# A change to a kernel

A Trainium2 kernel in raw Bass. Each change is traced through the code before it is run; then its result is given, and at the end why.

## The inputs

From the reference program:

~~~python
D_MODEL = 1024
BATCH = 1
SEQ = 256
DEPTH = 1
N_META = 16
CHUNK = 64
N_PAD = CHUNK - N_META
GLA_HEADS = 4
GLA_DK = 128
GLA_DV = 256
GLA_KEY = GLA_HEADS * GLA_DK
GLA_VAL = GLA_HEADS * GLA_DV
GATE_RANK = 16
GATE_TAU = 16.0
SSM_WIDTH = D_MODEL
SSM_GROUP = 16
SSM_GROUPS = SSM_WIDTH // SSM_GROUP
SSM_STATE = 64
D_FF = 4 * D_MODEL
EPS = 1e-6
Q_END = GLA_KEY
K_END = Q_END + GLA_KEY
V_END = K_END + GLA_VAL
R_END = V_END + GLA_VAL
A_END = R_END + GATE_RANK
U_END = A_END + SSM_WIDTH
G1_END = U_END + D_MODEL
IN_WIDTH = G1_END + D_MODEL
MEM_LEN = 256
M_HEADS = 4
M_DV = D_MODEL // 8
M_DQK = M_DV // 2
M_CONV = 4
M_CHUNK = 64
A_HEADS = 8
A_KV_HEADS = 2
A_DH = 64
WINDOW = 128
A_BLOCK = 128
X_HEADS = 4
X_DH = D_MODEL // X_HEADS
P_HEADS = 8
P_NKEYS = 128
P_EXPERTS = P_NKEYS * P_NKEYS
P_KEY_DIM = 128
P_TOPK = 16
P_TOKEN_BLOCK = 128
P_IN = sum(IN_SIZES)
MIX_WIDTH = M_HEADS * M_DV + A_HEADS * A_DH
_drawn_inputs = setup_inputs
def setup_inputs(seed=0):
    out = dict(first_inputs(seed))
    for name, value in second_inputs(seed + 1).items():
        if name != "x":
            out[name + "_2"] = value
    return out
def setup_inputs(seed=0):
    import zlib
    import numpy as np
    out = dict(_drawn_inputs(seed))
    spreads = {}
    factors = {'a_re': 8.0,
     'b_re': 3.515,
     'b_im': 3.522,
     'c_re': 3.534,
     'c_im': 3.562,
     'b_glu': 4.306,
     'g_mix_2': 7.583,
     'conv_b_2': 8.0,
     'b_igate_2': 200.0,
     'g_mhead_2': 8.0,
     'sinks_2': 8.0,
     'g_cross_2': 8.0,
     'g_mem_2': 8.0,
     'g_ffn_2': 8.0,
     'w_pq_2': 6.686,
     'sub_keys1_2': 6.816,
     'sub_keys2_2': 6.85,
     'expert_down_2': 7.399,
     'expert_up_2': 6.68,
     'g_final_2': 23.064}
    for name, (base, spread) in spreads.items():
        noise = np.random.default_rng([zlib.crc32(name.encode()), seed]).standard_normal(out[name].shape)
        drawn = base * np.exp(spread * noise) if base else spread * noise
        out[name] = __import__('jax').numpy.asarray(drawn.astype(out[name].dtype))
    for name, factor in factors.items():
        out[name] = (out[name] * factor).astype(out[name].dtype)
    return out
~~~

## The kernel

This version passes the check below. Parts that the changes do not touch are left out, as marked.

~~~python
from contextlib import ExitStack
import numpy as np
import concourse.bass as bass
from concourse import mybir
F32 = mybir.dt.float32
I32 = mybir.dt.int32
U32 = mybir.dt.uint32
ALU = mybir.AluOpType
ACT = mybir.ActivationFunctionType
AX = mybir.AxisListType
P = 128
D = 1024
KT = D // P
EPS = 1e-6
SEQ, META = 256, 16
T1 = META + SEQ
T2 = SEQ
CW = 256
RING = 4
FF = 4 * D
GH, GDK, GDV, GCH = 4, 128, 256, 64
GSTART = [0] + [META + GCH * i for i in range(SEQ // GCH)]
TOK1 = [(0, META), (META, P), (META + P, P)]
SG, SN, SHG = 64, 64, 16
ST = SG * SN // P
STAB = 4
ARENA = 16672
EARLY, PAIR, LATE = 16, 17, 12
KEYS = EARLY + 16 * PAIR + 44
MH, MQK, MV = 4, 64, 128
AH, AKV, ADH = 8, 2, 64
XH, XD = 4, 256
PH, PK, PTOP, PEXP = 8, 128, 16, 128 * 128
STEPS = [([0, 1, 2, 3], [1, 3]), ([4, 5, 6, 7], [5, 6, 7]), ([8, 9, 10, 11], [9, 11]), ([12, 13, 14, 15], [13, 15])]
STEPS0 = [(rows, []) for rows, _ in STEPS[:3]] + STEPS[3:]
# ... lines 36 to 42 stand in the diff
MAXNEG = -3.0e38
COLS = {}
_n = 0
for _name, _w in [("g_mix_pre", 8), ("g_mix_post", 8), ("g_ffn_pre", 8), ("g_ffn_post", 8), ("b_gate", 4),
                  ("gla_norm_g", 8), ("d_skip", 8), ("b_glu", 16), ("g_mix_2", 8), ("conv_w_2", 16),
                  ("conv_b_2", 4), ("g_mhead_2", 4), ("g_cross_2", 8), ("g_mem_2", 8), ("g_ffn_2", 8),
                  ("b_igate_2", 1), ("b_fgate_2", 1), ("sinks_2", 8)]:
    COLS[_name] = (_n, _w)
    _n += _w
NCOLS = _n
STREAM = [("u", 4), ("qk", 4), ("v", 4), ("r", 4), ("zg", 4), ("zs", 4), ("w_glu", 8), ("w_o_gla", 4),
          ("w_out", 4), ("xk0", 2), ("w_ff1", 16), ("w_ff2", 16), ("xk1", 2), ("xva", 3),
          ("mqk_mo", 4), ("aq_mv", 4), ("w_out_2", 4), ("xvb", 1), ("xq", 4), ("xo", 4), ("pq", 8)]
FIRST = {}
_n = 0
for _name, _w in STREAM:
    FIRST[_name] = _n
    _n += _w
NCHUNK = _n
def layout(x):
    c = np.ascontiguousarray
    w1, w2 = x["w_in"][0], x["w_in_2"][0]
    b = np.cumsum([0, 512, 512, 1024, 1024, 16, 1024, 1024, 1024])
    q, k, v, r, al, u, zg, zs = (w1[:, b[i]:b[i + 1]] for i in range(8))
    b2 = np.cumsum([0, 256, 256, 512, 512, 4, 4, 512, 128, 128])
    mq, mk, mv, mo, mi, mf, aq, ak, av = (w2[:, b2[i]:b2[i + 1]] for i in range(9))
    pair = np.arange(AH).reshape(2, 4).T.reshape(-1)
    aqp = aq.reshape(D, AH, ADH)[:, pair].reshape(D, -1)
    wo2 = x["w_out_2"][0]
    wo2 = np.concatenate([wo2[:512], wo2[512:].reshape(AH, ADH, D)[pair].reshape(-1, D)])
    def chunks(m):
        kk, n = m.shape
        return m.reshape(kk // D, KT, P, n // CW, CW).transpose(3, 0, 2, 1, 4).reshape(-1, P, KT * CW)
    g = {"u": u, "qk": np.concatenate([q, k], 1), "r": r, "zg": zg, "zs": zs, "v": v, "w_glu": x["w_glu"][0],
         "w_o_gla": x["w_o_gla"][0], "w_out": x["w_out"][0], "w_ff1": x["w_ff1"][0], "w_ff2": x["w_ff2"][0],
         "xk0": x["w_xk_2"][0][:, :2 * CW], "xk1": x["w_xk_2"][0][:, 2 * CW:],
         "xva": x["w_xv_2"][0][:, :3 * CW], "xvb": x["w_xv_2"][0][:, 3 * CW:], "mqk_mo": np.concatenate([mq, mk, mo], 1),
         "aq_mv": np.concatenate([aqp, mv], 1), "w_out_2": wo2, "xq": x["w_xq_2"][0], "xo": x["w_xo_2"][0],
         "pq": x["w_pq_2"][0]}
    fm = lambda m: m.reshape(-1, KT, P).transpose(2, 1, 0)
    table = np.zeros((P, NCOLS), np.float32)
    for name, (at, n) in COLS.items():
        v0 = x[name].reshape(-1)
        if name == "conv_w_2":
            table[:, at:at + n] = x[name][0].reshape(4, 4, P).transpose(2, 1, 0).reshape(P, 16)
        elif name in ("b_igate_2", "b_fgate_2"):
            table[0:4, at] = v0
        elif name == "sinks_2":
            table[:, at:at + n] = v0[None, pair]
        else:
            table[:, at:at + n] = v0.reshape(n, P).T
    h = np.concatenate([x["meta_tokens"], x["x"][0]], 0)
    cre, cim = (x[n][0].reshape(ST, 2, SHG, SN) for n in ("c_re", "c_im"))
    def cmat(m):
        o = np.zeros((2, SN, ST, 2, SHG), np.float32)
# ... lines 98 to 106 left out
    out = {
        "xT": fm(h), "w": np.concatenate([chunks(g[n]) for n, _ in STREAM]), "cols": table,
# ... lines 109 to 114 left out
        "g_final": np.broadcast_to(x["g_final_2"][None], (P, D)),
# ... lines 116 to 118 left out
def build(nc, a):
# ... lines 120 to 124 left out
    ring = sb("ring", [P, RING, KT, CW])
    feat = sb("feat", [P, 10, 8, T1])
    H, XN, SQ, UU, YS, QK, RR, ZG, ZS, EX = (feat[:, i] for i in range(10))
    FFH = feat[:, 3:7].rearrange("p s k t -> p (s k) t")[:, :, 0:T2]
    XNB, UUB, YSB, QKB, RRB, ZGB, ZSB, EXB = (s[:, :, META:T1] for s in (XN, UU, YS, QK, RR, ZG, ZS, EX))
    ZSF, YSF = ZS[:, :, 0:T2], YS[:, :, 0:T2]
    VT = sb("VT", [P, 3, D])
# ... lines 132 to 145 left out
    def carve(shape):
        n = int(np.prod(shape))
        v = arena[:, at[0]:at[0] + n]
        at[0] += n
        assert at[0] <= ARENA, at[0]
        if len(shape) == 2:
            v = v.rearrange("p (a b) -> p a b", a=shape[0])
        if len(shape) == 3:
            v = v.rearrange("p (a b c) -> p a b c", a=shape[0], b=shape[1])
        return v
    COS = carve([2 * STAB, T1])
    SIN = carve([2 * STAB, T1])
    BD = [carve([8, P]) for _ in range(2)]
    CM = [carve([ST, 2 * SHG]) for _ in range(3)]
    P1, P2, ZZ = (carve([2, T1]) for _ in range(3))
    WW = [carve([2, T1]) for _ in range(2)]
    R1, R2 = ([carve([2, T1]) for _ in range(4)] for _ in range(2))
    s5_end = at[0]
    SEL = VT[:, 0].rearrange("p (q c) -> p q c", q=8)
    LT = carve([4, ST])
    TURN, PROD = SQ[:, 0:4], SQ[:, 4:8]
    at[0] = 0
    GA, GB, GC, GE, GF, GI, GK = (carve([GH, T1]) for _ in range(7))
# ... lines 169 to 176 left out
    s_w = [sem(f"s_w{j}") for j in range(RING)]
# ... lines 178 to 217 left out
    def root_act(i):
# ... lines 219 to 221 left out
        (nc.scalar.activation(RT[:, 0, 0:T2], psN[:, 0:T2], ACT.Sqrt, bias=epsc[:, 0:1], scale=1.0 / D)
         .then_inc(s_rt, 1))
    def squares_act(j, src):
        nc.scalar.activation(SQ[:, 2 * j:2 * j + 2, 0:T2], src, ACT.Square).then_inc(s_sqp, 1)
    def memory_squares_act():
        nc.scalar.wait_ge(s_mem, 16)
        for half in range(2):
            v = slice(4 * half, 4 * half + 4)
            nc.scalar.activation(SQ[:, v, 0:T2], MEM[:, v], ACT.Square).then_inc(s_sqm, 1)
    def memory_sums_pe():
        for k in range(KT):
            if k % 4 == 0:
                nc.tensor.wait_ge(s_sqm, k // 4 + 1)
            mm = nc.tensor.matmul(psN[:, 0:T2], ones[:, :], SQ[:, k, 0:T2], start=(k == 0), stop=(k == KT - 1))
        mm.then_inc(s_ms, 1)
    def sums_pe(i, j):
# ... lines 238 to 240 left out
        for k in (2 * j, 2 * j + 1):
            mm = nc.tensor.matmul(psN[:, 0:T2], ones[:, :], SQ[:, k, 0:T2], start=(k == 0), stop=(k == KT - 1))
        if j == 3:
            mm.then_inc(s_ms, 1)
    def norm0_act():
        for half in range(2):
            v = slice(4 * half, 4 * half + 4)
            nc.scalar.wait_ge(s_x[half], 16)
            nc.scalar.activation(SQ[:, v], H[:, v], ACT.Square).then_inc(s_sq0, 1)
        nc.scalar.wait_ge(s_ms, 1)
        nc.scalar.activation(RT[:, 0, 0:T1], psN[:, 0:T1], ACT.Sqrt, bias=epsc[:, 0:1], scale=1.0 / D).then_inc(s_rt, 1)
    def norm0_pe():
        for k in range(KT):
            if k % 4 == 0:
                nc.tensor.wait_ge(s_sq0, k // 4 + 1)
            mm = nc.tensor.matmul(psN[:, 0:T1], ones[:, :], SQ[:, k], start=(k == 0), stop=(k == KT - 1))
# ... lines 257 to 293 left out
    def dense_pe(first, n, x, T, hook=None):
        def body(it):
            for j in range(RING):
                slot, b = (first + j) % RING, 2 * ((first + j) % 2)
                nc.tensor.wait_ge(s_w[slot], ((first + j) // RING + it + 1) * 16)
                if first + j >= 2:
                    nc.tensor.wait_ge(s_dev, first + j - 1 + RING * it)
                for m in range(2):
                    for k in range(KT):
                        mm = nc.tensor.matmul(psD[:, b + m, 0:T], ring[:, slot, k, m * P:(m + 1) * P],
# ... lines 304 to 311 left out
    def dense_act(first, n, T, out):
        def body(it):
            for j in range(RING):
                b = 2 * ((first + j) % 2)
                nc.scalar.wait_ge(s_chunk, first + j + 1 + RING * it)
# ... lines 317 to 324 left out
    BR, BI = (s[:, 0:4].rearrange("p k t -> p (k t)")[:, 0:8 * P].rearrange("p (q n) -> p q n", q=8) for s in (ZG, ZS))
# ... lines 326 to 617 left out
    def gla_state_pe(c):
# ... lines 619 to 625 left out
        for h in range(GH):
            mm = nc.tensor.matmul(psB[:, h // 2, (h % 2) * GDV:(h % 2) * GDV + GDV],
                                  KST[r:r + n, g, h, :], VT[r:r + n, g, h * GDV:(h + 1) * GDV],
# ... lines 629 to 653 left out
    def gla_out_pe(g):
# ... lines 655 to 658 left out
        for h in range(GH):
            for m in range(2):
# ... lines 661 to 663 left out
                mm = nc.tensor.matmul(o, VT[0:n, g, vcol:vcol + P], SCT[0:n, g, h, 0:n], start=True,
# ... lines 665 to 671 left out
    def gla_out_act(g):
# ... lines 673 to 677 left out
        nc.scalar.activation(SQ[:, :, t0 - META:t0 - META + n], QK[:, :, t0:t0 + n], ACT.Square).then_inc(s_osq, 1)
# ... lines 679 to 683 left out
    def gla_pe_norm():
        nc.tensor.wait_ge(s_osq, 2)
        for h in range(GH):
            for m in range(2):
                mm = nc.tensor.matmul((psB[:, 0], psB[:, 1], psY, psN)[h][:, 0:T2], ones[:, :], SQ[:, 2 * h + m, 0:T2],
# ... lines 689 to 705 left out
    CALLS = [24 if n == "v" else 16 for n, _ in FILL]
    filled = [0]
    def fill(n):
        for i in range(filled[0], min(filled[0] + n, sum(CALLS))):
# ... lines 710 to 715 left out
            slot = c % RING
            if e == 0:
                nc.tensor.wait_ge(s_w[slot], (c // RING + 1) * 16)
# ... lines 719 to 721 left out
            if name == "v":
# ... lines 723 to 726 left out
                mm = nc.tensor.matmul(psD[0:w, g == 0, (g == 2) * CW:(g == 2) * CW + CW], XN[:, k, t0:t0 + w],
                                      ring[:, slot, k, :], start=(k == 0), stop=(k == KT - 1), skip_group_check=True)
            else:
# ... lines 730 to 733 left out
                mm = nc.tensor.matmul(psD[:, m, 0:x.shape[2]], ring[:, slot, k, m * P:(m + 1) * P], x[:, k],
# ... lines 735 to 740 left out
    def halves(calls):
        n, at_ = 0, 0
        for (name, _), w in zip(FILL, CALLS):
# ... lines 744 to 748 left out
    def drain(upto):
        for i in range(drained[0], upto):
# ... lines 751 to 756 left out
            if name == "v" and m == 0:
                dst, src = VT[:, 1:3, j * CW:(j + 1) * CW], psD[:, 0, :].rearrange("p (g n) -> p g n", g=2)
            elif name == "v":
                dst, src = VT[0:META, 0, j * CW:(j + 1) * CW], psD[0:META, 1, 0:CW]
# ... lines 761 to 765 left out
    def chunk_pe(first, j, x, T, fresh=None, ready=None, clear=None, mid=None):
        c = first + j
        nc.tensor.wait_ge(s_w[c % RING], (c // RING + 1) * 16)
        if c >= 2:
            nc.tensor.wait_ge(s_dev, clear or c - 1)
        for m in range(2):
            for k in range(KT):
# ... lines 773 to 776 left out
                mm = nc.tensor.matmul(psD[:, 2 * (c % 2) + m, 0:T], ring[:, c % RING, k, m * P:(m + 1) * P],
# ... lines 778 to 786 left out
    def glu_half(i):
        c, m = FIRST["w_glu"] + i // 2, i % 2
        if m == 0:
            nc.tensor.wait_ge(s_w[c % RING], (c // RING + 1) * 16)
            nc.tensor.wait_ge(s_dev, c - 1)
        for k in range(KT):
            mm = nc.tensor.matmul(psD[:, 2 * (c % 2) + m, 0:T2], ring[:, c % RING, k, m * P:(m + 1) * P], YSB[:, k],
# ... lines 794 to 805 left out
    def ff2_pe(x, T):
        first = FIRST["w_ff2"]
        for mg in range(4):
            for kg in range(RING):
                c = first + 4 * mg + kg
                nc.tensor.wait_ge(s_w[c % RING], (c // RING + 1) * 16)
# ... lines 812 to 817 left out
                for m in range(2):
                    for k in range(KT):
                        mm = nc.tensor.matmul(psD[:, 2 * (mg % 2) + m, 0:T], ring[:, c % RING, k, m * P:(m + 1) * P],
                                              x[:, KT * kg + k], start=(kg == 0 and k == 0),
                                              stop=(kg == RING - 1 and k == KT - 1), skip_group_check=True)
# ... lines 823 to 833 left out
    XV = YS.rearrange("p k t -> p (k t)")[:, 0:2 * D].rearrange("p (s n) -> p s n", s=2)
    MQKP = QK[:, 0:4, :]
    MO = QK[:, 4:8, 0:T2]
    AQ = RR[:, 0:4, 0:T2]
    MVT = RR[:, 4:8].rearrange("p k t -> p (k t)")[:, 0:2 * 512].rearrange("p (s n) -> p s n", s=2)
    CAT = ZS[:, :, 0:T2]
    QX = EX[:, :, 0:T2]
    OX = QK[:, :, 0:T2]
    DEL = ZG[:, :, 0:T2]
    at[0] = 0
    WKV = carve([KT, CW])
    AK = carve([T2])
    AV = carve([2, P])
    MQK = carve([4, T2])
    NEGC = carve([P])
    MASK3 = carve([3, P])
    ROWS = carve([5, T2])
    SELH = carve([MH, P])
    ACOL = carve([2, MH])
    EXPM = carve([MH, T2])
    DTE = carve([MH, 3 * P])
    PTM = carve([MH, 3 * P])
    HM, RH = (UU.rearrange("p k t -> p (k t)")[:, i * MH * T2:(i + 1) * MH * T2].rearrange("p (h t) -> p h t", h=MH)
              for i in range(2))
    SB = carve([AH, 3 * P])
    MX, NMX, SUM, ESK = (carve([2, AH]) for _ in range(4))
    assert at[0] <= ARENA - KT * T2
    at[0] = 0
    XP = carve([XH, 2, T2])
    XPT = carve([XH, 2, T2])
    XMX, XNM, XSM, XRC = (carve([XH, 2]) for _ in range(4))
    at[0] = 0
    QH = feat[:, 3:5].rearrange("p s k t -> p (s k) t")[:, :, 0:T2]
    SCO = feat[:, 5:7].rearrange("p s k t -> p (s k t)")[:, 0:4096].rearrange("p (t x n) -> p t x n", t=2, x=16)
    XTOK, ACC = (feat[:, i].rearrange("p k t -> p (k t)")[:, 0:2 * D].rearrange("p (t d) -> p t d", t=2)
                       for i in (7, 9))
    SKT = carve([2, PK])
    VAL = carve([2, PTOP])
    IDX = carve([2, PTOP]).bitcast(U32)
    IDF = carve([2, PTOP])
    CS = carve([PTOP, PTOP])
    OH = carve([2, PTOP, PTOP])
    TV = carve([2, PH, PTOP])
    POS = carve([1, PTOP]).bitcast(U32)
    PA = carve([2, PTOP]).bitcast(U32)
    PAF = carve([2, PTOP])
    SELK = carve([2, PTOP])
    EID = carve([2, PH * PTOP]).bitcast(U32)
    IOTA = carve([PTOP])
    IOI = carve([PTOP]).bitcast(I32)
    GT = carve([2, PH, PTOP])
    GM = carve([2 * PH])
    AD = carve([2, PH * PTOP])
    DIAG = carve([NT, P])
    COEF = carve([2, PH * PTOP])
    ACB = VT[:, 2]
# ... lines 890 to 898 stand in the diff
     s_woc) = (sem(n) for n in (
         "s_mem", "s_kv", "s_c2", "s_if", "s_ifl", "s_conv", "s_silu", "s_mrow", "s_acol", "s_acs", "s_rb", "s_em",
         "s_dt", "s_de", "s_ms2", "s_pt", "s_num", "s_hm", "s_hsq", "s_hs", "s_hr", "s_cat", "s_akv", "s_aks",
         "s_ws", "s_wsb", "s_wmx", "s_wex", "s_wpn", "s_wt", "s_wtc", "s_wo_", "s_woc"))
    def tok_pe(first, j, x, mid=None):
        c = first + j
        nc.tensor.wait_ge(s_w[c % RING], (c // RING + 1) * 16)
        nc.tensor.wait_ge(s_dev, c - 1)
        for g in range(2):
            for k in range(KT):
                mm = nc.tensor.matmul(psD[:, 2 * (c % 2) + g, 0:CW], x[:, k, g * P:(g + 1) * P], ring[:, c % RING, k, :],
                                      start=(k == 0), stop=(k == KT - 1))
            if g == 0 and mid:
                mid()
        mm.then_inc(s_chunk, 1)
    def tok_act(first, j, dst):
        c = first + j
        nc.scalar.wait_ge(s_chunk, c + 1)
        (nc.scalar.activation(dst, psD[:, 2 * (c % 2):2 * (c % 2) + 2, 0:CW], ACT.Identity).then_inc(s_dev, 1))
    def pair_act(first, j, dst, func=ACT.Identity):
        c = first + j
        nc.scalar.wait_ge(s_chunk, c + 1)
        (nc.scalar.activation(dst, psD[:, 2 * (c % 2):2 * (c % 2) + 2, 0:T2], func).then_inc(s_dev, 1))
    def small2_pe():
        nc.tensor.wait_ge(s_kv, 16)
        for i in range(2):
            for k in range(KT):
                mm = nc.tensor.matmul(psY[0:MH, i * T2:(i + 1) * T2], wif[:, k, MH * i:MH * i + MH], XN2[:, k],
                                      start=(k == 0), stop=(k == KT - 1))
        mm.then_inc(s_if, 1)
        for k in range(KT):
            mm = nc.tensor.matmul(psB[:, 0, 0:T2], WKV[:, k, 0:P], XN2[:, k], start=(k == 0), stop=(k == KT - 1))
        for g in range(2):
            for k in range(KT):
                mm = nc.tensor.matmul(psB[:, 1, g * P:(g + 1) * P], XN2[:, k, g * P:(g + 1) * P], WKV[:, k, P:2 * P],
                                      start=(k == 0), stop=(k == KT - 1))
        mm.then_inc(s_akv, 1)
    def small2_act(link):
        nc.scalar.wait_ge(s_if, 1)
        r = ROWS[0:MH]
        nc.scalar.activation(r[:, 3], psY[0:MH, 0:T2], ACT.Identity, bias=col("b_igate_2", 0)[0:MH])
        link(nc.scalar.activation(r[:, 4], psY[0:MH, T2:2 * T2], ACT.Identity, bias=col("b_fgate_2", 0)[0:MH]))
        link(nc.scalar.activation(r[:, 0], r[:, 4], ACT.Abs))
        link(nc.scalar.activation(r[:, 0], r[:, 0], ACT.Exp, scale=-1.0))
        nc.scalar.activation(r[:, 0], r[:, 0], ACT.Ln, bias=1.0).then_inc(s_ifl, 1)
        nc.scalar.wait_ge(s_akv, 1)
        nc.scalar.activation(AK, psB[:, 0, 0:T2], ACT.Identity)
        nc.scalar.activation(AV[:, :, :], psB[:, 1, 0:2 * P].rearrange("p (g n) -> p g n", g=2),
                             ACT.Identity).then_inc(s_aks, 1)
    def conv_dve(link):
        for i in range(4):
            for k in range(4):
                x = MQKP[:, k, i:i + T2]
                if i == 0:
# ... lines 953 to 1035 left out
    def mnorm_act():
        nc.scalar.wait_ge(s_hm, MH)
        nc.scalar.activation(SQ[:, 0:MH, 0:T2], HM[:, :, :], ACT.Square).then_inc(s_hsq, 1)
# ... lines 1039 to 1041 left out
    def mnorm_pe():
        nc.tensor.wait_ge(s_hsq, 1)
        for h in range(MH):
            mm = nc.tensor.matmul(psB[:, h // 2, (h % 2) * T2:(h % 2) * T2 + T2], ones[:, :], SQ[:, h, 0:T2],
# ... lines 1046 to 1150 left out
            nc.tensor.wait_ge(s_xtc, h + 1)
            for m in range(2):
                for s in range(2):
                    mm = nc.tensor.matmul(RB[h][:, m * T2:(m + 1) * T2], XV[:, s, h * XD + m * P:h * XD + (m + 1) * P],
                                          XPT[:, h, s], start=(s == 0), stop=(s == 1))
            mm.then_inc(s_xo, 1)
    def cross_dve(link):
        sc = float(XD) ** -0.5
        for h in range(XH):
            nc.vector.wait_ge(s_xs, h + 1)
            link(nc.vector.tensor_reduce(XMX[:, h], RB[h][:, :].rearrange("p (t s) -> p t s", t=2), AX.X, ALU.max))
            nc.vector.tensor_scalar(XNM[:, h], XMX[:, h], -sc, None, ALU.mult).then_inc(s_xmx, 1)
        for h in range(XH):
            nc.vector.wait_ge(s_xex, h + 1)
            link(nc.vector.reciprocal(XRC[:, h], XSM[:, h]))
            for t in range(2):
                ins = nc.vector.tensor_scalar(XP[:, h, t], XP[:, h, t], XRC[:, h, t:t + 1], None, ALU.mult)
            ins.then_inc(s_xpn, 1)
        for h in range(XH):
            nc.vector.wait_ge(s_xt, h + 1)
            nc.vector.tensor_copy(XPT[:, h].rearrange("p s t -> p (s t)"), WB[h]).then_inc(s_xtc, 1)
    def cross_act():
        sc = float(XD) ** -0.5
        for h in range(XH):
            nc.scalar.wait_ge(s_xmx, h + 1)
            for t in range(2):
                ins = nc.scalar.activation(XP[:, h, t], RB[h][:, t * T2:(t + 1) * T2], ACT.Exp, bias=XNM[:, h, t:t + 1],
                                           scale=sc, accum_out=XSM[:, h, t:t + 1])
            ins.then_inc(s_xex, 1)
        for h in range(XH):
            nc.scalar.wait_ge(s_xo, h + 1)
            (nc.scalar.activation(OX[:, 2 * h:2 * h + 2], RB[h][:, :].rearrange("p (m t) -> p m t", m=2), ACT.Identity)
             .then_inc(s_xoc, 1))
    (s_sk, s_ps, s_psc, s_tt, s_ttc, s_eid, s_gate, s_io, s_gel, s_coef, s_usev, s_uset, s_diag, s_fin, s_fsq, s_frt) = (
        sem(n) for n in (
            "s_sk", "s_ps", "s_psc", "s_tt", "s_ttc", "s_eid", "s_gate", "s_io", "s_gel", "s_coef", "s_usev",
            "s_uset", "s_diag", "s_fin", "s_fsq", "s_frt"))
    s_gb = [sem(f"s_gb{j}") for j in range(PTOP)]
    s_qh, s_qe, s_psa = sem("s_qh"), sem("s_qe"), sem("s_psa")
    def steps(g):
        return STEPS0 if g == 0 else STEPS1 if g == 2 * PH - 1 else STEPS
    NDOT, NUP, NTURN, NCOEF = {}, {}, {}, {}
    vrows = trows = 0
    for _g in range(2 * PH):
        for _q, (_rows, _turned) in enumerate(steps(_g)):
            for _i in _rows:
                vrows += 1
                NDOT[_g, _i] = vrows
            for _i in _rows:
                if _i in _turned:
                    trows += 1
                    NTURN[_g, _i] = trows
                else:
                    vrows += 1
# ... lines 1205 to 1215 stand in the diff
        sums = ((psY, psN), (psB[:, 0], psB[:, 1]))
        def first_query():
            c = FIRST["pq"]
            nc.tensor.wait_ge(s_w[c % RING], (c // RING + 1) * 16)
            nc.tensor.wait_ge(s_dev, c - 1)
            def score(x):
                for t in range(2):
                    mm = nc.tensor.matmul(psB[:, x, t * PK:(t + 1) * PK], QH[:, x, t * P:(t + 1) * P], SKT[:, x],
                                          start=True, stop=True)
                mm.then_inc(s_ps, 1)
            for m in range(2):
                for k in range(KT):
                    if m == 0:
                        nc.tensor.wait_ge(s_xn, KT * 5 + k + 1)
                    mm = nc.tensor.matmul(psD[:, 2 * (c % 2) + m, 0:T2], ring[:, c % RING, k, m * P:(m + 1) * P],
                                          XN2[:, k], start=(k == 0), stop=(k == KT - 1))
                    if m == 0 and k == KT - 1:
                        mm.then_inc(s_qh, 1)
                    if m == 1 and k == 3:
                        nc.tensor.wait_ge(s_qe, 1)
                        score(0)
            mm.then_inc(s_chunk, 1)
            nc.tensor.wait_ge(s_dev, c + 1)
            score(1)
            turn(0)
        def turn(h):
            for half in range(2):
                if h:
                    nc.tensor.wait_ge(s_ttc, half + 1)
                for k in range(4):
                    mm = nc.tensor.transpose((psY, psN)[half][:, k * P:(k + 1) * P],
                                             XN2[:, 4 * half + k, h * P:(h + 1) * P], ident[:, :])
                mm.then_inc(s_tt, 1)
        def queries(h):
            chunk_pe(FIRST["pq"], h, XN2, T2)
            if h == 1:
                turn(1)
            nc.tensor.wait_ge(s_psc, max(h - 1, 1))
            nc.tensor.wait_ge(s_dev, FIRST["pq"] + h + 1)
            for t in range(2):
                for x in range(2):
                    mm = nc.tensor.matmul(psB[:, h % 2, (2 * t + x) * PK:(2 * t + x + 1) * PK],
                                          QH[:, 2 * h + x, t * P:(t + 1) * P], SKT[:, x], start=True, stop=True)
            mm.then_inc(s_ps, 1)
        def residual(t):
            for half in range(2):
                for k in range(4):
                    nc.tensor.matmul(sums[t][half][:, k * P:(k + 1) * P], H2[:, 4 * half + k, t * P:(t + 1) * P],
                                     ident[:, :], start=False, stop=True, skip_group_check=True)
        def weigh(t, g, fixed=1, first=False):
            for _, turned in steps(fixed):
                for i in turned:
                    nc.tensor.wait_ge(s_diag, NTURN[fixed, i] if g is None else NTURN[1, i] + NT * (g - 1))
                    for half in range(2):
                        row = GPAIR[pair(fixed, i)][:, D + 512 * half:D + 512 * half + 512]
                        mm = nc.tensor.matmul(sums[t][half][:, 0:512], DIAG[:, SLOT[i]], row, start=first, stop=True,
                                              skip_group_check=True)
                    first = False
                    mm.then_inc(s_uset, 1)
        nc.tensor.wait_ge(s_sk, 48)
        first_query()
        for h in range(1, PH):
            queries(h)
        nc.tensor.wait_ge(s_ttc, 4)
        weigh(0, None, 0, first=True)
        residual(0)
        with nc.tensor.Fori(1, PH, 1) as g:
            weigh(0, g)
        nc.tensor.wait_ge(s_psc, PH)
        weigh(1, None, PH, first=True)
        residual(1)
        with nc.tensor.Fori(PH + 1, 2 * PH - 1, 1) as g:
            weigh(1, g)
        weigh(1, None, 2 * PH - 1)
    def peer_act(link):
        def turned(h):
            for half in range(2):
                nc.scalar.wait_ge(s_tt, 2 * h + half + 1)
                (nc.scalar.activation(XTOK[:, h, 512 * half:512 * half + 512], (psY, psN)[half][:, :], ACT.Identity)
                 .then_inc(s_ttc, 1))
        c = FIRST["pq"]
        for x in range(2):
            if x == 0:
                nc.scalar.wait_ge(s_qh, 1)
            else:
                nc.scalar.wait_ge(s_chunk, c + 1)
            (nc.scalar.activation(QH[:, x], psD[:, 2 * (c % 2) + x, 0:T2], ACT.Identity)
             .then_inc(s_dev if x else s_qe, 1))
            nc.scalar.wait_ge(s_ps, x + 1)
            (nc.scalar.activation(SCO[:, :, x], psB[:, x, 0:2 * PK].rearrange("p (t n) -> p t n", t=2), ACT.Identity)
             .then_inc(s_psc if x else s_psa, 1))
        turned(0)
        for h in range(1, PH):
            pair_act(FIRST["pq"], h, QH[:, 2 * h:2 * h + 2])
            if h == 1:
                turned(1)
# ... lines 1312 to 1319 stand in the diff
                if g == PH and q == 0:
                    root(0)
        nc.scalar.activation(FS[:, 1, 3:4], epsc[:, 0:1], ACT.Sqrt)
        root(1)
    lastturn = {}
    def coefficients(g, q):
        t, h = g // PH, g % PH
        rows, turned = steps(g)[q]
        if q == 0:
            nc.scalar.wait_ge(s_eid, g + 1)
            nc.scalar.activation(GT[:, t, h], GT[:, t, h], ACT.Exp, accum_out=GM[:, g:g + 1])
        nc.scalar.wait_ge(s_usev, NDOT[g, rows[-1]])
        v = AD[:, t, PTOP * h + rows[0]:PTOP * h + rows[-1] + 1]
        nc.scalar.activation(v, v, ACT.Gelu).then_inc(s_gel, 1)
        if turned:
            nc.scalar.wait_ge(s_coef, NCOEF[g, q])
        for i in turned:
            k, c = SLOT[i], PTOP * h + i
            if k in lastturn:
                nc.scalar.wait_ge(s_uset, lastturn[k])
            lastturn[k] = NTURN[g, i]
            nc.scalar.activation(DIAG[:, k], ident[:, :], ACT.Identity, scale=COEF[:, t, c:c + 1]).then_inc(s_diag, 1)
    def root(t):
        if t:
            nc.scalar.wait_ge(s_usev, NUP[2 * PH - 1, PTOP - 1])
        else:
            nc.scalar.wait_ge(s_fin, 1)
        nc.scalar.activation(XTOK[:, t], ACC[:, t], ACT.Square, accum_out=FS[:, t, 0:1]).then_inc(s_fsq, 1)
        nc.scalar.wait_ge(s_fsq, t + 1)
        (nc.scalar.activation(FS[:, t, 1:2], FS[:, t, 0:1], ACT.Sqrt, bias=epsc[:, 0:1], scale=1.0 / D)
         .then_inc(s_frt, 1))
    def top8(vals, idx, src, n, link):
        v = nc.vector
        for r in range(n):
            ins = v.max(vals[:, r, 0:8], src[:, r])
        link(ins)
        for r in range(n):
            v.max_index(idx[:, r, 0:8], vals[:, r, 0:8], src[:, r])
        for r in range(n):
            ins = v.match_replace(src[:, r], vals[:, r, 0:8], src[:, r], MAXNEG)
        link(ins)
    def next8(vals, idx, src, n, link):
        v = nc.vector
        for r in range(n):
            ins = v.max(vals[:, r, 8:16], src[:, r])
        link(ins)
        for r in range(n):
            ins = v.max_index(idx[:, r, 8:16], vals[:, r, 8:16], src[:, r])
        link(ins)
    def route_dve(g, part, link):
        t, h = g // PH, g % PH
        tt = nc.vector.tensor_tensor
        src = SCO[:, t, 2 * h:2 * h + 2]
        sums = CS.rearrange("p a b -> p (a b)").unsqueeze(1)
        tv = TV[:, t, h:h + 1]
        if part == 0:
            for r in ((0, 1), (1, 2)) if g == 0 else ((0, 2),):
                r = slice(*r)
                if t == 0:
                    nc.vector.wait_ge(*((s_psa, 1) if r.stop == 1 else (s_psc, h + 1)))
                top8(VAL[:, r], IDX[:, r], src[:, r], r.stop - r.start, link)
                next8(VAL[:, r], IDX[:, r], src[:, r], r.stop - r.start, link)
        if part == 1:
            nc.vector.tensor_copy(IDF[:, :, :], IDX)
            link(tt(CS, VAL[:, 0].unsqueeze(2).to_broadcast([P, PTOP, PTOP]),
                    VAL[:, 1].unsqueeze(1).to_broadcast([P, PTOP, PTOP]), ALU.add))
            top8(tv, POS, sums, 1, link)
        if part == 2:
            next8(tv, POS, sums, 1, link)
            tt(GT[:, t, h], tv[:, 0], tv[:, 0, 0:1].to_broadcast([P, PTOP]), ALU.subtract)
            nc.vector.tensor_scalar(PA[:, 0], POS[:, 0], 4, None, ALU.logical_shift_right)
            link(nc.vector.tensor_scalar(PA[:, 1], POS[:, 0], 15, None, ALU.bitwise_and))
            link(nc.vector.tensor_copy(PAF[:, :, :], PA))
        if part == 3:
            oh = OH.rearrange("p c k j -> p (c k) j")
            wide = [P, 2 * PTOP, PTOP]
            if g == 0:
                nc.vector.wait_ge(s_io, 2)
            link(tt(oh, PAF.rearrange("p c k -> p (c k)").unsqueeze(2).to_broadcast(wide),
                    IOTA.unsqueeze(1).to_broadcast(wide), ALU.is_equal))
            link(tt(OH, OH, IDF.unsqueeze(2).to_broadcast([P, 2, PTOP, PTOP]), ALU.mult))
            link(nc.vector.tensor_reduce(SELK.rearrange("p c k -> p (c k)"), oh, AX.X, ALU.add))
# ... lines 1402 to 1420 stand in the diff
                 .then_inc(s_gb[b], 16))
    def down_dve(g, q):
        t, h = g // PH, g % PH
        for i in steps(g)[q][0]:
            b = pair(g, i)
            row = GPAIR[b][:, 0:D]
            c = PTOP * h + i
            nc.vector.wait_ge(s_gb[b], 16 * filled_pair(g, i))
            (nc.vector.tensor_tensor_reduce(row, row, XTOK[:, t], 1.0, 0.0, ALU.mult, ALU.add, AD[:, t, c:c + 1])
             .then_inc(s_usev, 1))
    def coef_dve(g, q, link):
        t, h = g // PH, g % PH
        rows = steps(g)[q][0]
        nc.vector.wait_ge(s_gel, NCOEF[g, q])
        if q == 0:
            link(nc.vector.reciprocal(GM[:, g:g + 1], GM[:, g:g + 1]))
        c = slice(PTOP * h + rows[0], PTOP * h + rows[-1] + 1)
        ins = nc.vector.scalar_tensor_tensor(out=COEF[:, t, c], in0=AD[:, t, c], scalar=GM[:, g:g + 1],
                                             in1=GT[:, t, h, rows[0]:rows[-1] + 1], op0=ALU.mult, op1=ALU.mult)
        ins.then_inc(s_coef, 1)
        nc.vector.wait_ge(s_coef, NCOEF[g, q])
    turns, begun = [0], set()
    def up_dve(g, q):
        t, h = g // PH, g % PH
        rows, turned = steps(g)[q]
        own = [i for i in rows if i not in turned]
# ... lines 1447 to 1453 stand in the diff
                nc.vector.wait_ge(s_usev, NUP[g, own[n - (1 if closed else 2)]])
            if (t, acc is ACB) not in begun:
                begun.add((t, acc is ACB))
                ins = nc.vector.tensor_scalar(acc, row, COEF[:, t, c:c + 1], None, ALU.mult)
            else:
                ins = nc.vector.scalar_tensor_tensor(out=acc, in0=row, scalar=COEF[:, t, c:c + 1], in1=acc,
                                                     op0=ALU.mult, op1=ALU.add)
            ins.then_inc(s_usev, 1)
    def peer_dve(link):
        dve = nc.vector
        def both(g, q):
            dve.wait_ge(s_usev, max(n for (x, i), n in NUP.items() if x == g and i <= steps(g)[q][0][-1]))
# ... lines 1466 to 1471 stand in the diff
            if t:
                link(ins)
            else:
                ins.then_inc(s_fin, 1)
        def scale(t):
            dve.wait_ge(s_frt, t + 1)
            link(dve.reciprocal(FS[:, t, 2:3], FS[:, t, 1:2]))
            dve.wait_ge(s_sk, 48)
            for half in range(2):
                v = slice(512 * half, 512 * half + 512)
                dve.scalar_tensor_tensor(out=ACC[:, t, v], in0=ACC[:, t, v], scalar=FS[:, t, 2:3], in1=GFIN[:, v],
                                         op0=ALU.mult, op1=ALU.mult).then_inc(s_done, 1)
        for g in range(2):
            for part in range(4):
                route_dve(g, part, link)
        for g in range(2 * PH):
            for q in range(len(steps(g))):
                if g % PH == 0 and q == 0:
                    dve.wait_ge(s_ttc, 2 * (g // PH) + 2)
                down_dve(g, q)
                if g + 2 < 2 * PH:
                    route_dve(g + 2, q, link)
                if g == 2 * PH - 1 and q == 3:
                    close(1)
                coef_dve(g, q, link)
                up_dve(g, q)
                if g == PH and q == 0:
# ... lines 1499 to 1505 stand in the diff
    def finish(sp):
        for t in range(2):
            for half in range(2):
                v = slice(512 * half, 512 * half + 512)
                sp.wait_ge(s_done, 2 * t + half + 1)
                sp.dma_start(a["out"][t * P:(t + 1) * P, v], ACC[:, t, v]).then_inc(s_out, 16)
        sp.wait_ge(s_out, 64)
    s_done = sem("s_done")
    @block.sync
    def _(sp):
        for i in range(2):
            sp.dma_start(H[:, 4 * i:4 * i + 4], a["xT"][:, 4 * i:4 * i + 4]).then_inc(s_x[i], 16)
        sp.dma_start(cols[:, :], a["cols"]).then_inc(s_cols, 16)
        w = a["w"]
        def load(j, c):
            sp.dma_start(ring[:, j].rearrange("p k n -> p (k n)"),
                         w[bass.ds(c, 1)].rearrange("a p n -> p (a n)") if not isinstance(c, int) else w[c]
                         ).then_inc(s_w[j], 16)
        for j in range(RING):
            load(j, j)
        with sp.Fori(1, NCHUNK // RING, 1) as it:
            for j in range(RING):
                sp.wait_ge(s_chunk, RING * it + (j + 1 - RING))
                load(j, RING * it + j)
        finish(sp)
    @block.gpsimd
    def _(pool):
        g = nc.gpsimd
        n = [0]
        def link(ins):
            n[0] += 1
            ins.then_inc(s_p, 1)
            pool.wait_ge(s_p, n[0])
        g.memset(ones[:, :], 1.0)
        g.memset(epsc[:, :], EPS)
        g.memset(rmask[:, :], 1.0)
        g.memset(ident[:, :], 0.0)
        link(g.memset(SEL, 0.0))
        rm = rmask[:, :].rearrange("p (h t) -> p h t", h=GH)
        for t in GSTART:
            g.memset(rm[:, :, t:t + 1], 0.0)
        g.affine_select(out=ident[:, :], in_=ident[:, :], compare_op=ALU.not_equal, fill=1.0, base=0,
                        pattern=[[-1, P]], channel_multiplier=1)
        v = SEL[0:ST].rearrange("p q (r c) -> p q r c", r=4)
        g.affine_select(out=v, in_=v, compare_op=ALU.not_equal, fill=1.0, base=0,
                        pattern=[[-4, 8], [-1, 4], [0, 32]], channel_multiplier=1)
        link(g.affine_select(out=cmask[:, :], in_=ones[:, :], compare_op=ALU.is_ge, fill=0.0, base=0,
                             pattern=[[1, P]], channel_multiplier=-1))
        g.memset(cmask[0:GCH, GCH:P], 0.0).then_inc(s_const, 1)
        g.iota(TIME[:, :].bitcast(I32), pattern=[[1, T1]], base=-(T1 // 2), channel_multiplier=0).then_inc(s_time, 1)
        pool.wait_ge(s_time, 1)
        g.tensor_copy(TIME[:, :], TIME[:, :].bitcast(I32)).then_inc(s_time, 1)
        pool.wait_ge(s_s5c, 32)
        flat2 = lambda v: v.rearrange("p j h -> p (j h)")
# ... lines 1560 to 1584 left out
        g.iota(IOI, pattern=[[1, PTOP]], base=0, channel_multiplier=0).then_inc(s_io, 1)
# ... lines 1586 to 1589 left out
    def _(act):
# ... lines 1591 to 1647 left out
        for j in range(3, 2 * RING):
# ... lines 1649 to 1651 left out
        for j in range(RING):
# ... lines 1653 to 1713 left out
    def _(dve):
# ... lines 1715 to 1734 left out
        for j in range(RING):
# ... lines 1736 to 1742 left out
        def square(it):
            for j in range(RING):
# ... lines 1745 to 1767 left out
    def _(pe):
# ... lines 1769 to 1801 left out
        fill(sum(CALLS) - filled[0])
# ... lines 1803 to 1814 left out
        for j in range(1, RING):
# ... lines 1816 to 1827 left out
        dense_pe(FIRST["w_ff1"] + RING, 3, XN2, T2)
# ... lines 1829 to 1869 left out
def kernel(**inputs):
# ... lines 1871 to 1877 left out
    args["out"] = nc.dram_tensor("out_0", (SEQ, D), F32, kind="ExternalOutput").ap()
    build(nc, args)
    r = run_bass_kernel_spmd(nc, [{"in_" + k: v for k, v in ins.items()}], core_ids=[0])
    return r.results[0]["out_0"].reshape(1, SEQ, D)
~~~

## The check

Each version is built for the chip and then run in the instruction-level simulator with its race detector on. The run must end, and the outputs must be finite and agree with the reference within bounds. A version can fail by a data race, a semaphore race, a deadlock, NaN or inf, wrong values, a read of memory that it has not written, or a refusal by the build. The simulator fills memory that was never written with NaN and refuses most reads of bytes that still belong to an earlier tile.

## Change 1, to the kernel above

~~~diff
--- before.py
+++ after.py
@@ -36,7 +36,7 @@
 STEPS1 = STEPS[:3] + [([12, 13], []), ([14, 15], [])]
 SLOT = {i: k for k, i in enumerate(i for _, turned in STEPS for i in turned)}
 NT = len(SLOT)
-SOON = 9
+SOON = [2, 3, 4, 12, 13, 14, 15, 0, 1]
 MQK_SCALE = MQK ** -0.5
 MAGIC = 1.5 * 2.0 ** 23
 NEG = -1.0e30
@@ -890,9 +890,9 @@
     GFIN = rmask[:, 0:D]
     FS = carve([2, 4])
     slot = lambda v: v.rearrange("p k t -> p (k t)")[:, 0:2 * D]
-    GPAIR = [carve([2 * D]) for _ in range(6)] + [VT[:, 0:2].rearrange("p a d -> p (a d)"), slot(SQ), slot(ZS)]
-    assert len(GPAIR) == SOON
-    GPAIR += [slot(feat[:, i]) for i in (1, 3, 4)] + [slot(ring[:, j]) for j in range(RING)]
+    soon = [carve([2 * D]) for _ in range(6)] + [VT[:, 0:2].rearrange("p a d -> p (a d)"), slot(SQ), slot(ZS)]
+    late = [slot(feat[:, i]) for i in (1, 3, 4)] + [slot(ring[:, j]) for j in range(RING)]
+    GPAIR = [soon[SOON.index(i)] if i in SOON else late.pop(0) for i in range(PTOP)]
     assert len(GPAIR) == PTOP
     (s_mem, s_kv, s_c2, s_if, s_ifl, s_conv, s_silu, s_mrow, s_acol, s_acs, s_rb, s_em, s_dt, s_de, s_ms2, s_pt,
      s_num, s_hm, s_hsq, s_hs, s_hr, s_cat, s_akv, s_aks, s_ws, s_wsb, s_wmx, s_wex, s_wpn, s_wt, s_wtc, s_wo_,
@@ -1205,11 +1205,11 @@
                     NUP[_g, _i] = vrows
             NCOEF[_g, _q] = len(NCOEF) + 1
     def pair(g, i):
-        return i % SOON if g == 0 else i
+        return SOON[i % len(SOON)] if g == 0 else i
     def filled_pair(g, i):
         if g == 0:
-            return i // SOON + 1
-        return g + sum(j % SOON == i for j in range(PTOP))
+            return i // len(SOON) + 1
+        return g + sum(pair(0, j) == i for j in range(PTOP))
     def used(g, i):
         return (s_usev, NUP[g, i]) if (g, i) in NUP else (s_uset, NTURN[g, i])
     def peer_pe():
@@ -1312,8 +1312,8 @@
             nc.scalar.wait_ge(s_ps, h + 2)
             (nc.scalar.activation(SCO[:, :, 2 * h:2 * h + 2], psB[:, h % 2].rearrange("p (t x n) -> p t x n", t=2, x=2),
                                   ACT.Identity).then_inc(s_psc, 1))
-            if h in (3, 5, 6, 7):
-                coefficients(0, (3, 5, 6, 7).index(h))
+            if h in (2, 4, 5, 7):
+                coefficients(0, (2, 4, 5, 7).index(h))
         for g in range(1, 2 * PH):
             for q in range(len(steps(g))):
                 coefficients(g, q)
@@ -1402,19 +1402,17 @@
             (nc.vector.scalar_tensor_tensor(out=EID[:, t, h * PTOP:(h + 1) * PTOP], in0=SELK[:, 0], scalar=float(PK),
                                             in1=SELK[:, 1], op0=ALU.mult, op1=ALU.add).then_inc(s_eid, 1))
     def gathers_pool():
+        last = {}
         for g in range(2 * PH):
             t, h = g // PH, g % PH
             nc.gpsimd.wait_ge(s_eid, g + 1)
             for i in range(PTOP):
                 b = pair(g, i)
-                if g == 0 and i >= SOON:
-                    nc.gpsimd.wait_ge(*used(0, i - SOON))
-                if g == 1 and i < SOON:
-                    nc.gpsimd.wait_ge(*used(0, i + SOON if i + SOON < PTOP else i))
-                if g == 1 and i == SOON:
+                if b in last:
+                    nc.gpsimd.wait_ge(*used(*last[b]))
+                elif g:
                     nc.gpsimd.wait_ge(s_ps, PH + 1)
-                if g > 1:
-                    nc.gpsimd.wait_ge(*used(g - 1, i))
+                last[b] = g, i
                 c = h * PTOP + i
                 (nc.gpsimd.indirect_dma_start(GPAIR[b], None, a["expert"],
                                               bass.IndirectOffsetOnAxis(ap=EID[:, t, c:c + 1], axis=0))
@@ -1447,7 +1445,7 @@
         for n, i in enumerate(own):
             k = turns[0]
             turns[0] += 1
-            closed = g == 2 * PH - 1 and q >= 3
+            closed = g == 2 * PH - 1 and q >= 2
             acc = (ACC[:, t], ACB)[0 if closed else k % 2]
             row, c = GPAIR[pair(g, i)][:, D:2 * D], PTOP * h + i
             if n >= 2 or closed and n:
@@ -1466,6 +1464,8 @@
             link(dve.tensor_tensor(ACC[:, g // PH], ACC[:, g // PH], ACB, ALU.add))
         def close(t):
             dve.wait_ge(s_uset, max(n for (g, _), n in NTURN.items() if g // PH == t))
+            if t:
+                dve.wait_ge(s_usev, NUP[2 * PH - 1, 10])
             for half, ps in enumerate((psY[:, :], psN[:, :]) if t == 0 else (psB[:, 0], psB[:, 1])):
                 v = ACC[:, t, 512 * half:512 * half + 512]
                 ins = dve.tensor_tensor(v, v, ps, ALU.add)
@@ -1499,7 +1499,7 @@
                     close(0)
                 if g == PH and q == 1:
                     scale(0)
-                if g == PH - 1 and q == 3 or g == 2 * PH - 1 and q == 2:
+                if g == PH - 1 and q == 3 or g == 2 * PH - 1 and q == 1:
                     both(g, q)
         scale(1)
     s_out = sem("s_out")
~~~

### Trace

1. The diff, hunk by hunk.
 - `SOON` becomes the list [2, 3, 4, 12, 13, 14, 15, 0, 1].
 - `GPAIR` is rebuilt: nine "soon" buffers go to those indices, seven "late" ones to 5..11.
 - `pair` and `filled_pair` follow the list; semaphores `s_gb[b]`.
 - `peer_act` issues `coefficients(0, q)` at h = 2, 4, 5, 7 instead of 3, 5, 6, 7.
 - `gathers_pool` takes its waits from a `last` dict; `s_usev`, `s_uset`, `s_ps`.
 - `closed` starts at q = 2 of g = 15; accumulators `ACC`, `ACB`.
 - `close(1)` gains a wait on `s_usev`.
 - `both` for g = 15 moves from q = 2 to q = 1.

2. Buffers. `soon` keeps its physical order: six carves, VT[:, 0:2], SQ, ZS. So GPAIR[2,3,4,12,13,14] are carves 0..5, [15] is VT, [0] SQ, [1] ZS. The comprehension pops `late` for i = 5..11: feat 1, 3, 4, then ring 0..3. That is seven pops from seven entries, and the length assert gives 16. Arena space is unchanged. For g = 0, row i has pair `SOON[i % 9]`, so rows 0..8 land in the same physical memory and order as before, and rows 9..15 reuse carves 0..5 and VT. The first use of each soon region therefore has the same gating.

3. Fill counts. GPAIR[2]: rows 0 and 9 of g = 0 give counts 1 and 2; at g = 1, `g + sum(...)` is 1 + 2 = 3, the third fill. GPAIR[0]: row 7 only, so g = 1 gives 2. GPAIR[5]: no fill in g = 0, so g = 1 gives 1. GPAIR[15]: rows 6 and 15, so g = 1 gives 3. At g = 15, GPAIR[0] expects 16 fills, one per g. All agree with the number of gathers issued to `s_gb[b]`.

4. Does every refill wait for the last reader? In g = 0, i = 9 has b = 2, last (0,0): wait NUP[0,0]. i = 15 has b = 15, last (0,6). In g = 1, i = 0 waits on (0,7), 1 on (0,8), 2..4 on (0,9..11), 12 and 14 on `s_usev` for the same rows, 13 and 15 on `s_uset`. From g = 2 on, `last[b]` is (g-1, i), the removed line's own wait. The removed g = 1 waits covered (0,9..15), (0,7), (0,8); each is now attached to the buffer it protects.

5. Late buffers: feat 1 (presumably `XN2`, whose definition is not printed), feat 3 and 4 (`QH`), and the ring. Formerly Pool had waited for all of g = 0 before touching them. Is `s_ps >= 9` alone enough? `s_ps` gets 1 from score(0), 1 from score(1), and 1 from each of queries 1..7: nine in all. The ninth increment is on the last score matmul. It follows every query matmul, `turn(0)` and `turn(1)` in PE program order, and the Trainium skill states that matmuls complete in program order. Before it PE waited on `s_dev` for the last `QH` write by ACT, and on `s_w` for the ring loads: 108 chunks, with pq 4..7 filling slots 0..3 last. `residual` reads `H2`, which the old order did not protect either at this point; its definition is left out. In the old order, `s_uset` for row 15 preceded `residual(0)`, so `H2` cannot have depended on those waits. The branch `elif g:` repeats the wait for i = 5..11, and Pool's first such gather is held by it.

6. PE's turned rows. `weigh(0, None, 0)` uses pair(0,13) = 13 and pair(0,15) = 15; carve 4 and VT hold rows 13 and 15 at that time. Row 13 replaced row 4 only after `used(0,4)`. In the runtime loops `pair(1, i)` is i, the same for every g >= 1. Refills wait on `s_uset`, incremented by the second half's matmul.

7. Could the earlier `coefficients(0,0)` deadlock? At h = 2 ACT first raises `s_psc` to 3, then waits `s_eid >= 1` and `s_usev >= NDOT[0,3]`. DVE needs routes 0 and 1 first: `s_psc >= 2`, met at h = 1, and `s_ttc >= 2`, met by `turned(0)`. `down_dve(0,0)` precedes `route_dve(2,0)`, whose `s_psc >= 3` is met already. Then `coef_dve(0,0)` takes the gelu.
 - h = 4: `NDOT[0,7]` needs gathers 4..7, unguarded, and `up_dve(0,0)`.
 - h = 5: rows 8..11; Pool needs used(0,0..2), from the up of q = 0.
 - h = 7: rows 12..15; Pool needs used(0,3..6), from q = 0 and 1. Had this call been before the h = 7 copy, nothing would break either, since DVE's routes need only `s_psc` 3 until g = 1.
 PE's queries wait only on ACT and loads, and ACT's waits are met by DVE without any later query. No cycle appears. Pool at g = 1, i = 5 waits for PE's last score, which needs ACT's h = 7 `pair_act` and, through the `coefficients` calls before it, of Pool nothing later than its g = 0 gathers. Pool at i = 13 waits for `s_uset`, after `coef_dve(0,3)`, which needs only g = 0 gathers.

8. The closing steps of g = 15: rows 0-3 (own 0, 2), 4-7 (own 4), 8-11 (own 8, 10), 12-13, 14-15. `both` after q = 1 waits `s_usev` for `NUP[15,4]`, the largest own up to row 7. DVE raises `s_usev` in order, so all earlier writes of `ACC` and `ACB` are covered. Its add is linked. `ACB` must not be written later: `closed` is true from q = 2, and `acc` is `ACC` for rows 8, 10, 12..15. Each half is consistent with the other, so no contribution is dropped or doubled.

9. Ordering on `ACC` on DVE, where the Trainium skill warns that back-to-back reads after writes are unsafe without a semaphore. Row 8 follows the linked `both`. Row 10: `closed and n` waits for NUP[15,8]. `close(1)` comes after `down_dve(15,3)` and before `coef_dve(15,3)`, so is row 10's write complete there? The new `s_usev` wait for NUP[15,10] closes that, and 10 is in NUP as an own row. The second add's `link` covers both halves, being later on a FIFO engine, and row 12 follows it. Row 13 waits for row 12. Row 14 has n = 0 and no wait of its own; `coef_dve(15,4)` waited on `s_gel`, whose ACT side waited for NDOT[15,15], later than NUP[15,13]. Row 15 waits for row 14, and `root(1)` waits for NUP[15,15].

10. `close(1)` still waits for the last turned row, NTURN[15,11]; its DIAG comes from `coefficients(15,2)`, done by ACT without q = 3. PSUM reads of psB therefore follow the final PE write.

11. Weighing. No fault was found. The riskiest accesses are the g = 1 gathers into feat 1, 3, 4 and the ring, closed by `nc.gpsimd.wait_ge(s_ps, PH + 1)`, and the `ACC` read in `close(1)`, closed by its new `s_usev` wait. Left-out users of these names stay a small uncertainty. The version is expected to pass.

Verdict before the run: it passes the check (chance of passing: 88 in 100).

### Result

The version passed the check. It also gave the right result on a Trainium2 chip.

## Why change 1 passed

A near version failed with a data race:

~~~text
RaceCondition: Single-core race (core 0)
READ(feat) without proper synchronization with prior op WRITE(feat) which is DVE instruction #1680, but this READ is only synchronized with DVE instructions through #1679.
[cut]
~~~

From that version to this one:

~~~diff
--- before.py
+++ after.py
@@ -1465,4 +1465,6 @@
         def close(t):
             dve.wait_ge(s_uset, max(n for (g, _), n in NTURN.items() if g // PH == t))
+            if t:
+                dve.wait_ge(s_usev, NUP[2 * PH - 1, 10])
             for half, ps in enumerate((psY[:, :], psN[:, :]) if t == 0 else (psB[:, 0], psB[:, 1])):
                 v = ACC[:, t, 512 * half:512 * half + 512]
~~~

The change moves `both` for the last routing group from q = 2 to q = 1 and lets `closed` start at q = 2. Rows 8 and 10 of g = 15 are therefore added straight into `ACC` after `both` has finished. `close(1)`, called at q = 3, then reads `ACC` on the same engine.

Between row 10's add and that read stand `down_dve(15, 3)` and a wait on `s_uset`. The gather waits in `down_dve` and the `s_uset` wait are not completion waits on row 10's add. Before the change, `both` after q = 2 waited on `s_usev` for every own row up to 11 and linked its own add.

The new line `dve.wait_ge(s_usev, NUP[2 * PH - 1, 10])` replaces that protection. Row 10 waits for row 8, so this value covers both.

The near version lacks only this wait. Its message reports a READ of feat, where `ACC` lives, synchronized through DVE #1679 while the WRITE is #1680. Likely #1680 is row 10's add and #1679 row 8's, for which row 10 had waited; the message names no source line.

The deciding rule is the one the race detector applies: a same-engine read after write on VectorE needs a semaphore wait or an explicit drain, whatever the program order. The Trainium skill's VectorE page gives the ground for it, but it measured stale reads between consecutive ops and found that one intervening VectorE op removed them. Here the two dot products of `down_dve(15, 3)` stand between, so the message shows a missing wait and not a stale value seen on a chip.

The trace in hindsight. The forecast was right. Step 9 decided it: it asked whether row 10's write is complete at `close(1)` and closed the question with the `NUP[15,10]` wait, exactly the line whose absence raced in the near version. Step 5 rested partly on unprinted lines: "presumably `XN2`" for feat 1, and `H2`, whose definition is left out, though its argument from the old `s_uset` order does not need that definition. The pass settles for the simulator the doubts over the early g = 1 gathers behind `s_ps`, the changed refill waits and the earlier `coefficients` calls. The separate run gave right values on a chip.

To carry over. When a change moves a combining step earlier or redirects later VectorE adds into the accumulator, check that the next same-engine reader comes after a wait that covers the last such add (on its semaphore value or a later one, directly or through another engine) or after an explicit drain, because the moved step's wait no longer covers it.
